# A change to a kernel

A Trainium2 kernel in Tile. Each change is traced through the code before it is run; then its result is given, and at the end why.

## The inputs

From the reference program:

~~~python
D_MODEL = 1024
BATCH = 1
SEQ = 512
DEPTH = 2
N_MIXERS = 2
N_RWKV_LAYERS = (DEPTH + 1) // 2
N_DSA_LAYERS = DEPTH // 2
N_META = 16
D_FF = 2816
NORM_EPS = 1e-6
HEAD_DIM = 64
ROPE_DIM = HEAD_DIM // 4
ROPE_THETA = 500000.0
RWKV_HEADS = D_MODEL // HEAD_DIM
D_DECAY_LORA = 64
D_AAA_LORA = 64
D_GATE_LORA = 160
RWKV_LN_EPS = 64e-5
ATT_HEADS = D_MODEL // HEAD_DIM
ATT_KV_HEADS = 4
ATT_GROUP = ATT_HEADS // ATT_KV_HEADS
IDX_HEADS = 8
IDX_DIM = 64
TOPK_MAX = 256
Q_BLOCK = 128
ATT_Q_W = ATT_HEADS * HEAD_DIM
ATT_KV_W = ATT_KV_HEADS * HEAD_DIM
IDX_Q_W = IDX_HEADS * IDX_DIM
ATT_SPLITS = (ATT_Q_W, ATT_Q_W + ATT_KV_W, ATT_Q_W + 2 * ATT_KV_W,
              ATT_Q_W + 2 * ATT_KV_W + IDX_Q_W, ATT_Q_W + 2 * ATT_KV_W + IDX_Q_W + IDX_DIM)
ATT_IN_W = ATT_Q_W + 2 * ATT_KV_W + IDX_Q_W + IDX_DIM + IDX_HEADS
kernel_name = "hybrid_rwkv7_dsa_macaron"
_drawn_inputs = setup_inputs
def setup_inputs(seed: int = 0) -> dict:
    key = jax.random.key(seed)
    ks = jax.random.split(key, 32)
    f32 = jnp.float32
    def nrm(k, shape, scale):
        return jax.random.normal(k, shape, f32) * scale
    D = D_MODEL
    A = N_RWKV_LAYERS
    S = N_DSA_LAYERS
    return {
        "x": nrm(ks[0], (BATCH, SEQ, D), 1.0),
        "meta": nrm(ks[1], (N_META, D), 1.0),
        "norm_g": 1.0 + nrm(ks[2], (DEPTH, 3, D), 0.02),
        "ffn_w_in": nrm(ks[3], (DEPTH, 2, D, 2 * D_FF), D ** -0.5),
        "ffn_w_out": nrm(ks[4], (DEPTH, 2, D_FF, D), D_FF ** -0.5),
        "rk_mix": jax.random.uniform(ks[5], (A, 6, D), f32),
        "rk_w_r": nrm(ks[6], (A, D, D), D ** -0.5),
        "rk_w_k": nrm(ks[7], (A, D, D), D ** -0.5),
        "rk_w_v": nrm(ks[8], (A, D, D), D ** -0.5),
        "rk_w_o": nrm(ks[9], (A, D, D), D ** -0.5),
        "rk_w0": -0.6 + nrm(ks[10], (A, D), 0.3),
        "rk_w1": nrm(ks[11], (A, D, D_DECAY_LORA), D ** -0.5),
        "rk_w2": nrm(ks[12], (A, D_DECAY_LORA, D), 0.1 * D_DECAY_LORA ** -0.5),
        "rk_a0": nrm(ks[13], (A, D), 0.1),
        "rk_a1": nrm(ks[14], (A, D, D_AAA_LORA), D ** -0.5),
        "rk_a2": nrm(ks[15], (A, D_AAA_LORA, D), 0.1 * D_AAA_LORA ** -0.5),
        "rk_g1": nrm(ks[16], (A, D, D_GATE_LORA), D ** -0.5),
        "rk_g2": nrm(ks[17], (A, D_GATE_LORA, D), D_GATE_LORA ** -0.5),
        "rk_k_k": 0.85 + nrm(ks[18], (A, D), 0.05),
        "rk_k_a": 1.0 + nrm(ks[19], (A, D), 0.05),
        "rk_r_k": nrm(ks[20], (A, RWKV_HEADS, HEAD_DIM), 0.1),
        "rk_lnx_g": 1.0 + nrm(ks[21], (A, D), 0.02),
        "rk_lnx_b": nrm(ks[22], (A, D), 0.02),
        "at_w_in": nrm(ks[23], (S, D, ATT_IN_W), D ** -0.5),
        "at_q_g": 1.0 + nrm(ks[24], (S, HEAD_DIM), 0.02),
        "at_k_g": 1.0 + nrm(ks[25], (S, HEAD_DIM), 0.02),
        "at_w_o": nrm(ks[26], (S, ATT_Q_W, D), ATT_Q_W ** -0.5),
    }
def setup_inputs(seed=0):
    import zlib
    import numpy as np
    out = dict(_drawn_inputs(seed))
    spreads = {}
    factors = {'rk_w1': 5.015,
     'rk_w2': 4.946,
     'rk_k_k': 5.362,
     'rk_lnx_g': 3.678,
     'rk_lnx_b': 3.611,
     'at_q_g': 8.0,
     'at_k_g': 8.0}
    for name, (base, spread) in spreads.items():
        noise = np.random.default_rng([zlib.crc32(name.encode()), seed]).standard_normal(out[name].shape)
        drawn = base * np.exp(spread * noise) if base else spread * noise
        out[name] = __import__('jax').numpy.asarray(drawn.astype(out[name].dtype))
    for name, factor in factors.items():
        out[name] = (out[name] * factor).astype(out[name].dtype)
    return out
~~~

## The kernel

This version passes the check below. Parts that the changes do not touch are left out, as marked.

~~~python
import math
from contextlib import ExitStack, contextmanager
import numpy as np
import concourse.bass as bass
import concourse.tile as tile
from concourse import mybir
from concourse._compat import with_exitstack
F32 = mybir.dt.float32
F32R = mybir.dt.float32r
I32 = mybir.dt.int32
AF = mybir.ActivationFunctionType
OP = mybir.AluOpType
AX = mybir.AxisListType
D = 1024
DT = 8
# ... lines 16 to 20 left out
A = (0, 272)
# ... lines 22 to 27 left out
CH = 32
# ... lines 29 to 48 left out
        tiles = []
# ... lines 50 to 59 left out
def proj_steps():
# ... lines 61 to 70 left out
    for step in rest + [("g1", d) for d in range(DT)]:
        s.append(step)
        done += 4 * len(step[3]) if step[0] == "d" else 2
# ... lines 74 to 76 left out
def proj_blocks():
    out = []
    for kind, *a in proj_steps():
        if kind == "d":
            out += [blk(a[0], d, m) for m in range(4 * a[1], 4 * a[1] + 4) for d in a[2]]
        elif kind == "lora":
            out.append(blk(a[0], a[1], 0))
        elif kind == "wa2":
            out.append(blk("wa2", 0, a[0]))
        elif kind == "g1":
# ... lines 87 to 118 left out
    (_, _, c0, c1), at = u[-1]
# ... lines 120 to 125 left out
        for (key, k, c0, c1), at in u:
# ... lines 127 to 129 left out
class Weights:
    def __init__(self, nc, pool, wall, units, raw_bufs, bufs, ahead):
        self.nc, self.pool, self.wall, self.units = nc, pool, wall, units
        self.raw_bufs, self.bufs, self.ahead = raw_bufs, bufs, ahead
        self.flat = [(u, p) for u, unit in enumerate(units) for p in unit]
# ... lines 135 to 145 left out
    def round(self, last):
        n = len(self.units)
        while self.nhi <= min(last, n - 1):
# ... lines 149 to 152 left out
            self.nc.scalar.activation(hi[:, :r.shape[1]], r, AF.Copy)
# ... lines 154 to 167 left out
    def take(self, piece):
        u, (p, at) = self.flat[self.pos]
# ... lines 170 to 174 left out
        s = slice(at, at + piece[3] - piece[2])
        return self.hi[u][:, s], self.lo[u][:, s]
class Clock:
# ... lines 178 to 189 left out
    def span(self, ap):
        row = ap.ap[0][0] or 1
        lo = ap.offset % row
        p = ap.offset // row
# ... lines 194 to 224 left out
        at = [self.when(engine, a, any(a is o for o in outs)) for a in aps]
# ... lines 226 to 255 left out
        self.engine, self.name, self.clock = engine, name, clock
# ... lines 257 to 293 left out
class Split:
# ... lines 295 to 298 left out
    def at(self, k, r):
        s = slice(r[0] - self.t0, r[1] - self.t0)
# ... lines 301 to 321 left out
def trunk(ctx, tc, wall, units, h0, vec, cstd, gqk, out, stop=None, gap=0.0, share=400.0, slack=200.0, fulls={}):
# ... lines 323 to 331 left out
    psum = ctx.enter_context(tile_pool("psum", space=bass.MemoryType.PSUM))
    dram = ctx.enter_context(tile_pool("dram", space=bass.MemoryType.DRAM))
# ... lines 334 to 338 left out
    load_h(A, 0, 2)
    W.load()
    W.load()
    load_h(A, 2, 4)
    W.load()
    load_h(A, 4, 8)
# ... lines 345 to 369 left out
    def bbank(tag="bg"):
        return psum.tile([128, 512], F32, name=tag, bufs={"bg": 3, "ry": 1}[tag])
    def mm3(p, w, x, first, last):
        nc.tensor.matmul(p, w[0], x[0], start=first, stop=False)
        nc.tensor.matmul(p, w[0], x[1], start=False, stop=False)
        nc.tensor.matmul(p, w[1], x[0], start=False, stop=last)
    def split(hi, lo, src):
        nc.scalar.activation(hi, src, AF.Copy)
# ... lines 378 to 385 left out
    class Norm:
# ... lines 387 to 403 left out
        def stat(self, r, keep=True):
# ... lines 405 to 409 left out
            p = bbank()
# ... lines 411 to 420 left out
            def spread():
                p = bbank()
                for j in range(nq):
                    nc.tensor.matmul(p[:, j * q:j * q + q], y[:, j:j + 1].to_broadcast([q, 128]), ident[:q, :q],
                                     start=True, stop=True)
                self.rstd[r] = p
                if keep:
                    self.rstd[r] = work.tile([128, 272], F32, name="rstd", bufs=2)
                    nc.scalar.activation(self.rstd[r][:, :n], p[:, :n], AF.Copy)
# ... lines 430 to 449 left out
        def gain(self, d, X, r):
            hi, lo = X.at(d, r)
            hs, g = h[:, d, r[0]:r[1]], col(self.gcol + d)
            nc.scalar.activation(hi, hs, AF.Copy, scale=g)
# ... lines 454 to 458 left out
    def residual(m, r, p, c):
        s = slice(*r)
        nc.vector.scalar_tensor_tensor(h[:, m, s], p, c, h[:, m, s], op0=OP.mult, op1=OP.add)
    def ffn(l, j, r, X, HID, nxt=None, done=None, groups=(0, 4), norm=None):
# ... lines 463 to 465 left out
        def gate_up(pg, pu, f):
# ... lines 467 to 478 left out
            lag.later(2, lambda: nc.scalar.activation(hi, t[:, :n], AF.Copy))
# ... lines 480 to 486 left out
        for g in range(*groups):
            f0, f1 = GROUPS[g]
            fs = list(range(f0, f1))
            if g == 0:
                tiles = [m for f in (0, 1) for m in (f, FT + f)]
                ps = [bank() for _ in tiles]
                for d in range(DT):
                    for m, p in zip(tiles, ps):
                        w, x = W.take(blk(win, d, m)), X.at(d, r)
                        yield p[:, :n], *w, *x
                        mm3(p[:, :n], w, x, d == 0, d == DT - 1)
# ... lines 498 to 506 left out
            for f in fs:
                ps = []
                for m in (f, FT + f):
                    ps.append(bbank() if g == 0 and f == 2 and (m == f or norm) else bank())
                    for d in range(DT):
                        w, x = W.take(blk(win, d, m)), X.at(d, r)
                        yield ps[-1][:, :n], *w, *x
                        mm3(ps[-1][:, :n], w, x, d == 0, d == DT - 1)
# ... lines 515 to 526 left out
            for i, (f, m) in enumerate(first_tiles(f0, f1)):
# ... lines 528 to 533 left out
                mm3(ps[m][:, :n], w, x, f == f0, f == f1 - 1)
# ... lines 535 to 538 left out
            for m in range(3, DT):
                p = bank()
                for f in range(f0, f1):
                    w, x = W.take(blk(wout, f, m)), HID.at(f - f0, r)
                    yield p[:, :n], *w, *x
                    mm3(p[:, :n], w, x, f == f0, f == f1 - 1)
# ... lines 545 to 552 left out
    def step(c):
# ... lines 554 to 558 left out
        elif isinstance(x, tuple):
            c.ready = clock.late(*x)
        elif x is not None:
            c.ready = max(c.ready, clock.t["tensor"] if x > 0 else 0.0) + x
        return x is not None
    def run(main, name=""):
        full = fulls.get(name, FULL.get(name, 3000.0))
        for need in main:
            stuck = []
            while need:
# ... lines 569 to 571 left out
                if not step(c):
# ... lines 573 to 575 left out
            while clock.t["tensor"] < end and max(clock.t["vector"], clock.t["scalar"]) < clock.t["tensor"] + full:
# ... lines 577 to 579 left out
                if not step(c):
                    stuck.append(c)
    def drain():
        stuck = []
        while chains:
            c = min((c for c in chains if c not in stuck), key=lambda c: c.ready)
            clock.t["tensor"] = max(clock.t["tensor"], c.ready)
            stuck = [] if step(c) else stuck + [c]
    def early(main, norm, r, at=12, X=None, start=0):
# ... lines 589 to 595 left out
        for i, c in enumerate(main):
            if i == at:
                spread = mine(norm.stat, r)
            elif i > at and spread and own.ready + gap < clock.t["tensor"]:
# ... lines 600 to 610 left out
    class Range:
        def __init__(self, r):
            self.r = r
            self.pad = 16 if r == A else 0
            self.n = r[1] - r[0] + self.pad
            self.nch = self.n // CH
            self.have = set()
            self.parts = [(0, 8, 32), (8, 9, 16)] if self.pad else [(0, 8, 32)]
            self.L, self.T = {}, {}
    hnlast = consts.tile([128, DT, 1], F32, name="hnlast")
    def chunks(ap):
        return ap.rearrange("p (c t) -> p c t", t=CH)
    def proj(R, norm, sp, core, XB):
        r, n, pad, nch = R.r, R.n, R.pad, R.nch
        n0 = n - pad
        hn2 = [core.tile([128, 4, 1 + 288], F32, name="ynat", bufs=2) for _ in range(2)]
        hn = [hn2[d // 4][:, d % 4] for d in range(DT)]
        for i in range(2):
            if pad:
                nc.gpsimd.memset(hn2[i][:, :, 0:1], 0.0)
                nc.gpsimd.memset(hn2[i][:, :, 1 + n0:1 + n], 0.0)
            else:
                nc.vector.tensor_copy(hn2[i][:, :, 0:1], hnlast[:, 4 * i:4 * i + 4])
        if r not in norm.rstd:
            spread = norm.stat(r)
            W.prefetch(1)
            spread()
        xx = [core.tile([128, 4, 288], F32, name="bu", bufs=2) for _ in range(2)]
        if pad:
            for i in range(2):
                nc.gpsimd.memset(xx[i][:, :, n0:n], 0.0)
        xm, late = {}, []
        def mix(i, d):
            x = work.tile([128, 288], F32, name="tb", bufs=4)
            nc.vector.scalar_tensor_tensor(x[:, :n], xx[d // 4][:, d % 4, :n], col(MIX + 8 * i + d),
                                           hn[d][:, 1:1 + n], op0=OP.mult, op1=OP.add)
            hi = sp.tile([128, 288], F32R, name="xm_hi", bufs=XB)
            lo = sp.tile([128, 288], F32R, name="xm_lo", bufs=XB)
            def make():
                nc.scalar.activation(hi[:, :n], x[:, :n], AF.Copy)
                nc.gpsimd.tensor_tensor(lo[:, :n], x[:, :n], hi[:, :n].bitcast(F32), op=OP.subtract)
                xm[i, d] = (hi[:, :n], lo[:, :n])
            if late:
                late.pop()()
            late.append(make)
        queue = [(i, d) for i in (2, 1, 4, 3, 0, 5) for d in range(DT)]
        free = [XB]
        def mixes(k):
            while k and queue and free[0]:
                i, d = queue.pop(0)
                if i == 2:
                    norm.apply(d, r, hn[d][:, 1:1 + n0])
                    nc.vector.tensor_sub(xx[d // 4][:, d % 4, :n0], hn[d][:, 0:n0], hn[d][:, 1:1 + n0])
                mix(i, d)
                if i == 2 and pad:
                    nc.vector.tensor_copy(hnlast[:, d], hn[d][:, n0:n0 + 1])
                free[0] -= 1
                k -= 1
        def need(i, d):
            while (i, d) not in xm:
                if free[0] and queue:
                    mixes(1)
                else:
                    late.pop()()
            return xm[i, d]
        R.AR = core.tile([128, DT, 9, 2, CH], F32, name="AR")
        R.BKV = core.tile([128, DT, 9, 3, CH], F32, name="BKV")
        pa_ = core.tile([128, 2, DT, 297], F32, name="gm")
        R.P = pa_[:, 0].rearrange("p m (c t) -> p m c t", t=33)
        R.a = pa_[:, 1]
        R.sg = core.tile([128, 2, 288], F32, name="sg")
        nc.gpsimd.memset(R.P[:, :, :, 0:1], 0.0)
        lhi = sp.tile([128, 288], F32R, name="lhi")
        llo = sp.tile([128, 288], F32R, name="llo")
        mixes(3)
        def evac(key, m, p):
            dst = R.AR[:, m, :nch, 1] if key == "wr" else R.BKV[:, m, :nch, 1 if key == "wk" else 2]
            nc.scalar.activation(dst, chunks(p), AF.Copy)
            R.have.add((key, m))
        def lora_end(p):
            lf = work.tile([128, 288], F32, name="ta")
            nc.scalar.activation(lf[0:64, :n], p[0:64, :n], AF.Tanh)
            nc.scalar.activation(lf[64:128, :n], p[64:128, :n], AF.Copy)
            split(lhi[:, :n], llo[:, :n], lf[:, :n])
# ... lines 695 to 703 stand in the diff
            nc.vector.tensor_tensor_scan(y, cst["reset"][:, :33 * nch], y, 0.0, op0=OP.mult, op1=OP.add)
        def powers(kind, i):
            ms = slice(4 * i, 4 * i + 4)
            if kind == "E":
                for m in range(4 * i, 4 * i + 4):
                    nc.scalar.activation(R.BKV[:, m, :nch, 0], R.P[:, m, :nch, 1:33], AF.Exp, bias=up, scale=EHALF)
            else:
                nc.scalar.activation(R.P[:, ms, :nch], R.P[:, ms, :nch], AF.Sigmoid, bias=down, scale=-EHALF)
                R.have |= {("P", m) for m in range(4 * i, 4 * i + 4)}
        mixof = {"wk": 2, "lw": 1, "la": 4, "wv": 3, "wr": 0}
        ps, pl, pg = {}, None, None
        for kind, *st in proj_steps():
            if kind == "d":
                key, g, ds = st
                if ds[0] == 0:
                    ps = [bank() for _ in range(4)]
                x = [need(mixof[key], d) for d in ds]
                mixes(len(ds))
                for m, p in enumerate(ps, 4 * g):
                    for d in ds:
                        w = W.take(blk(key, d, m))
                        yield p[:, :n], *w, *x[d - ds[0]]
                        mm3(p[:, :n], w, x[d - ds[0]], d == 0, d == DT - 1)
                    if ds[-1] == DT - 1:
                        evac(key, m, p[:, :n])
                free[0] += g * len(ds)
                mixes(g * len(ds))
                yield
            elif kind == "lora":
                key, d = st
                if pl is None:
                    pl = bbank("ry")
                mm3(pl[:, :n], W.take(blk(key, d, 0)), need(mixof[key], d), st == ["lw", 0], st == ["la", DT - 1])
                free[0] += 1
                mixes(1)
                if st == ["la", DT - 1]:
                    lora_end(pl)
                yield
            elif kind == "wa2":
                decay(st[0])
                yield
            elif kind in "EP":
                powers(kind, st[0])
            else:
                d = st[0]
                pg = pg or (bank(), bank())
                x = need(5, d)
                for m in range(2):
                    mm3(pg[m][:, :n], W.take(blk("g1", d, m)), x, d == 0, d == DT - 1)
                free[0] += 1
                mixes(1)
                if d == DT - 1:
                    for i, k in ((0, 128), (1, 64)):
                        sg = R.sg[:k, i, :n]
                        nc.scalar.activation(sg, pg[i][:k, :n], AF.Sigmoid)
                yield
        R.have.add("all")
    def prep(R, core):
        n, nch = R.n, R.nch
        q = 96 if R.pad else 128
        nq = n // q
        expand = core.tile([128, 1024], F32, name="prod")
        nc.sync.dma_start(expand[:16], cstd[:16, CST_EXPAND:])
        def pieces(m, p):
            k3 = R.BKV[:, m, :nch, 1]
            b3 = R.BKV[:, m, :nch, 0]
            a = R.a[:, m, :n]
            kk = work.tile([128, 288], F32, name="pa", bufs=1)[:, :n]
            t = work.tile([128, 288], F32, name="pb", bufs=1)[:, :n]
            kc, tk = chunks(kk), chunks(t)
            P = R.P[:, m, :nch, 1:33]
            nc.scalar.activation(t, a, AF.Identity, bias=col(OKA + m), scale=col(KA + m))
            nc.vector.scalar_tensor_tensor(kc, k3, col(KK + m), chunks(p[:, :n]), op0=OP.mult, op1=OP.mult)
            nc.vector.scalar_tensor_tensor(R.AR[:, m, :nch, 0], kc, -1.0, R.P[:, m, :nch, 0:32],
                                           op0=OP.mult, op1=OP.mult)
            nc.gpsimd.tensor_tensor(kk, kk, a, op=OP.mult)
            z = work.tile([128, 288], F32, name="pz", bufs=1)[:, :n]
            nc.vector.tensor_mul(chunks(z), P, b3)
            yield -500
            nc.vector.tensor_mul(tk, tk, k3)
            nc.vector.scalar_tensor_tensor(b3, chunks(z), 2.0, b3, op0=OP.subtract, op1=OP.mult)
            nc.scalar.activation(R.PC[:, :8, m, 0], R.P[:, m, :8, 32], AF.Copy, scale=math.exp(UP))
            if R.pad:
                nc.scalar.activation(R.PC[:, 8:9, m, 0], R.P[:, m, 8:9, 32 - R.pad], AF.Copy, scale=math.exp(UP))
            nc.vector.scalar_tensor_tensor(k3, tk, -1.0, b3, op0=OP.mult, op1=OP.mult)
            nc.vector.scalar_tensor_tensor(b3, kc, -1.0, b3, op0=OP.mult, op1=OP.mult)
            yield -500
        def squares(m):
            t = work.tile([128, 288], F32, name="pa" if m % 2 else "pb", bufs=1)[:, :n]
            nc.scalar.activation(chunks(t), R.BKV[:, m, :nch, 1], AF.Square, scale=col(KK + m))
            return t
        pss = bbank()
        pv = pss[:, :nq * 16].rearrange("p (q h) -> p q h", h=16)
        t = squares(0)
        for m in range(DT):
            nxt = squares(m + 1) if m < DT - 1 else None
            yield 0 if m else 3000
            for i in range(nq):
                nc.tensor.matmul(pv[:q, i, 2 * m:2 * m + 2], t[:, i * q:(i + 1) * q], cst["hsel"],
                                 start=True, stop=True)
            t = nxt
        ss = work.tile([128, 3, 16], F32, name="kss", bufs=1)[:q, :nq]
        rn = work.tile([128, 3, 16], F32, name="krn", bufs=1)[:q, :nq]
        nc.vector.tensor_scalar(ss, pv[:q], 1e-24, None, op0=OP.max)
        it = work.tile([128, 3, 16], I32, name="kri", bufs=1)[:q, :nq]
        a2 = work.tile([128, 3, 16], F32, name="kra", bufs=1)[:q, :nq]
        newton(rn, ss, it, a2)
        yield 0
        prt = bbank()
        for i in range(nq):
            nc.tensor.transpose(prt[:16, i * q:(i + 1) * q], rn[:, i], ident[:q, :q])
        rt = core.tile([128, 288], F32, name="rs")[:16]
        nc.scalar.activation(rt[:, :n], prt[:16, :n], AF.Copy)
        yield 0
        for m in range(DT + 1):
            if m < DT:
                while ("P", m) not in R.have:
                    yield None
                ahead = bbank()
                nc.tensor.matmul(ahead[:, :n], expand[:16, m * 128:(m + 1) * 128], rt[:, :n], start=True, stop=True)
            if m:
                yield from pieces(m - 1, p)
            p = ahead
        for m in range(DT):
            while ("wr", m) not in R.have:
                yield None
            r3 = R.AR[:, m, :nch, 1]
# ... lines 831 to 845 stand in the diff
                R.L[i], R.T[i] = (dram.tile([2, c1 - c0, 8, CH, CH], F32, name=f"{n}{c1 - c0}") for n in "LT")
                done = c0
            if c == c1 - 1 or c % 2 == 0:
                for par in range(2):
                    nc.gpsimd.dma_start(R.L[i][par, done - c0:c + 1 - c0].rearrange("c q s t -> s (c q) t"),
                                      R.G[64 * par:64 * par + 32, done:c + 1, :, 0:32]
                                      .rearrange("s c q t -> s (c q) t"))
                done = c + 1
            if c == c1 - 1:
                R.have.add(("L", i))
    def inverse(R, core):
        def load(i):
            c0, c1, nt = R.parts[i]
            k = 16 * (c1 - c0)
            if nt == CH:
                L = core.tile([128, CH, CH], F32, name="ynat", bufs=2)
            else:
                L = work.tile([128, 288], F32, name="pz", bufs=1)[:, :nt * nt].rearrange("p (s t) -> p s t", t=nt)
            nc.gpsimd.dma_start(L[:k], R.L[i].rearrange("p c q s t -> (p c q) s t")[:, :nt, :nt])
            return L
        def there(i):
            yield 5000
            R.have.add(("T", i))
        nxt = None
        for i, (c0, c1, nt) in enumerate(R.parts):
            while ("L", i) not in R.have:
                yield None
            L = nxt or load(i)
            k = 16 * (c1 - c0)
            pr = core.tile([128, 1024], F32, name="prod")
            if nt == CH:
                TT = core.tile([128, CH, CH], F32, name="ynat", bufs=2)
            else:
                TT = pr[:, 512:512 + nt * nt].rearrange("p (s t) -> p s t", t=nt)
            nc.gpsimd.memset(TT[:k], 0.0)
            nc.gpsimd.memset(TT[:k].rearrange("p s t -> p (s t)")[:, 0:nt * nt:nt + 1], 1.0)
            yield 5000
            ns = 0
            for t in range(nt - 1):
                a, b = t + 1, nt - 1 - t
                pv = pr[:k, :a * b].rearrange("p (a b) -> p a b", b=b)
                dst = TT[:k, 0:t + 1, t + 1:nt]
                nc.vector.tensor_tensor(pv, TT[:k, 0:t + 1, t:t + 1].to_broadcast([k, a, b]),
                                        L[:k, t:t + 1, t + 1:nt].to_broadcast([k, a, b]), op=OP.mult)
                nc.vector.tensor_add(dst, dst, pv)
                ns += 150 + 2.1 * a * b
                if ns > 500:
                    yield -500
                    ns = 0
            nxt = load(i + 1) if ("L", i + 1) in R.have else None
            nc.gpsimd.dma_start(R.T[i].rearrange("p c q s t -> (p c q) s t")[:, :nt, :nt], TT[:k])
            for n0, n1 in ((c0, c0 + 1), (c0 + 1, c1)):
                for par in range(2):
                    if n0 < n1:
                        nc.gpsimd.dma_start(R.G[64 * par:64 * par + nt, n0:n1, :, 0:nt]
                                          .rearrange("s c q t -> s (c q) t"),
                                          R.T[i][par, n0 - c0:n1 - c0, :, :nt, :nt].rearrange("c q s t -> s (c q) t"))
            beside(there(i))
        R.have.add("inverse")
    def scan(R, core, S):
        def tiles():
            bu = core.tile([128, 2, DT, 64], F32, name="bu", bufs=2)
            return bu[:, 0], bu[:, 1]
        def transposes(c, half, bkn, uv):
            ms = slice(4 * half, 4 * half + 4)
            yield "bg", R.BKV[:, ms, c]
            p = bbank()
# ... lines 913 to 922 stand in the diff
        ynat = None
        for c in range(R.nch):
            bkn, uv = nxt
            more = c + 1 < R.nch
            while ("T", next(i for i, x in enumerate(R.parts) if c < x[1])) not in R.have:
                yield None
# ... lines 929 to 938 stand in the diff
                                     start=False, stop=True, skip_group_check=True)
            rs = core.tile([128, DT, 64], F32, name="rs")
            nc.scalar.activation(rs[0:32], rv[0:32], AF.Copy)
            nc.vector.tensor_copy(rs[64:96], rv[64:96])
            if more:
                nxt = tiles()
                yield from transposes(c + 1, 0, *nxt)
            if c % 4 == 3 or not more:
                while "inverse" not in R.have:
                    yield None
                beside(bonus(R, c - c % 4, c % 4 + 1))
            yield "bg", rs
            u = bbank()
            u3 = u.rearrange("p (m i) -> p m i", i=64)
            for m in range(DT):
                for o in (0, 64):
                    nc.tensor.matmul(u3[o:o + 32, m], R.G[o:o + 32, c, m, 0:32], rs[o:o + 32, m],
                                     start=True, stop=True)
            nc.scalar.activation(uv[0:32], u3[0:32], AF.Copy)
# ... lines 958 to 986 stand in the diff
                if more:
                    beside(posts)
                else:
                    yield from posts
    def bonus(R, c0, k):
        n = CH * k
        def rk(m):
            both = work.tile([128, 288], F32, name="pb" if m % 4 else "pa", bufs=1)
            ts = both[:, :128], both[:, 128:256]
            for j, t in enumerate(ts):
                nc.gpsimd.tensor_tensor(chunks(t[:, :n]), R.AR[:, m + j, c0:c0 + k, 1],
                                        R.BKV[:, m + j, c0:c0 + k, 1], op=OP.mult)
                nc.scalar.activation(t[:, :n], t[:, :n], AF.Identity, scale=col(RK + m + j))
            return ts
        t = rk(0)
        for m in range(0, DT, 2):
            yield "bg", t[0][:, :n], t[1][:, :n]
            p = bbank()
            for j in range(2):
                nc.tensor.matmul(p[:, j * 128:j * 128 + n], bd, t[j][:, :n], start=True, stop=True)
            if m + 2 < DT:
                t = rk(m + 2)
            for j in range(2):
                nc.vector.tensor_tensor(R.AR[:, m + j, c0:c0 + k, 1], chunks(p[:, j * 128:j * 128 + n]),
                                        R.BKV[:, m + j, c0:c0 + k, 2], op=OP.mult)
        R.have.add(("bonus", c0))
    def post(R, core, y, c0, k):
        n = CH * k
        st = work.tile([128, 4, 16], F32, name="st", bufs=1)
        it = work.tile([128, 16], I32, name="sti", bufs=1)
        sq = core.tile([128, 16, 64], F32, name="prod")
        mu, va, rs, tt = (st[:n, i] for i in range(4))
        b3 = lambda ap: ap.unsqueeze(2).to_broadcast([n, 16, 64])
        nc.vector.tensor_reduce(mu, y[:n], axis=AX.X, op=OP.add)
        nc.vector.tensor_scalar(mu, mu, 1.0 / 64, None, op0=OP.mult)
        nc.vector.tensor_sub(y[:n], y[:n], b3(mu))
        nc.scalar.activation(sq[:n], y[:n], AF.Square)
        yield 0
        nc.vector.tensor_reduce(va, sq[:n], axis=AX.X, op=OP.add)
        nc.vector.tensor_scalar(va, va, 1.0 / 64, 64e-5, op0=OP.mult, op1=OP.add)
        newton(rs, va, it[:n], tt)
        yield 0
        nc.vector.tensor_mul(y[:n], y[:n], b3(rs))
        while ("bonus", c0) not in R.have:
            yield None
        yield 0
        for m0 in range(0, DT, 4):
            yield "bg", y[:n]
            p = bbank()
            pq = p.rearrange("p (m t) -> p m t", t=128)
            for m in range(m0, m0 + 4):
                nc.tensor.transpose(pq[:, m - m0, :n], y[:n].rearrange("p (m o) i -> p m (o i)", o=2)[:, m],
                                    ident[:n, :n])
            for m in range(m0, m0 + 4):
                z = R.AR[:, m, c0:c0 + k, 1]
                nc.vector.scalar_tensor_tensor(z, chunks(pq[:, m - m0, :n]), col(LNG + m), z,
                                               op0=OP.mult, op1=OP.add)
    def core_work(R, core, S):
        def first():
            while ("wk", DT - 1) not in R.have:
                yield None
            R.PC = core.tile([128, 9, DT, 1], F32, name="PC")
            yield from prep(R, core)
            while "all" not in R.have:
                yield None
            yield from lmat(R, core)
        def second():
            while ("L", 0) not in R.have:
                yield None
            yield from scan(R, core, S)
        beside(second(), first(), inverse(R, core))
    def outproj(R, sp, nxt):
        n, pad, r = R.n, R.pad, R.r
        shi = sp.tile([128, 2, 288], F32R, name="lhi")
        slo = sp.tile([128, 2, 288], F32R, name="llo")
        nc.gpsimd.memset(shi[64:128, 1].bitcast(F32), 0.0)
        nc.gpsimd.memset(slo[:, 1].bitcast(F32), 0.0)
        split(shi[:, 0, :n], slo[:, 0, :n], R.sg[:, 0, :n])
        nc.scalar.activation(shi[:64, 1, :n], R.sg[:64, 1, :n], AF.Copy)
        nc.scalar.activation(slo[:32, 1, :n], R.sg[:32, 1, :n], AF.Copy)
# ... lines 1067 to 1069 left out
        def gate(m):
            p = bbank()
            mm3(p[:, :n], W.take(blk("g2", 0, m)), (shi[:, 0, :n], slo[:, 0, :n]), True, False)
# ... lines 1073 to 1076 left out
            nc.vector.scalar_tensor_tensor(chunks(t[:, :n]), R.AR[:, m, :R.nch, 1], col(LNB + m),
# ... lines 1078 to 1089 left out
        for d in range(DT):
            if d + 3 < DT:
                gate(d + 3)
            for m in range(3):
                mm3(ps[m][:, :n], W.take(blk("wo", d, m)), xs[d], d == 0, d == DT - 1)
# ... lines 1095 to 1097 left out
        for m in range(3, DT):
            p = bank()
            for d in range(DT):
                mm3(p[:, :n], W.take(blk("wo", d, m)), xs[d], d == 0, d == DT - 1)
# ... lines 1102 to 1104 left out
    def first(main):
        for i, c in enumerate(main):
# ... lines 1107 to 1109 left out
    def ffn_stage(l, j, r, nxt, name, other=None):
        with tile_pool(name) as sp:
# ... lines 1112 to 1125 left out
    with tile_pool("core") as core:
        S = core.tile([128, DT, 64], F32, name="S")
        nc.gpsimd.memset(S, 0.0)
        RA, RB = Range(A), Range(B)
        ffn_stage(0, 0, A, norms[1], "f00a", other=(norms[0], B))
        core_work(RA, core, S)
        with tile_pool("pA") as sp:
# ... lines 1133 to 1135 left out
        with tile_pool("oA") as sp:
            run(early(outproj(RA, sp, norms[2]), norms[1], B))
        core_work(RB, core, S)
        with tile_pool("pB") as sp:
            run(early(proj(RB, norms[1], sp, core, 12), norms[2], A), "pB")
        ffn_stage(0, 1, A, norms[3], "f01a")
        drain()
        with tile_pool("oB") as sp:
            run(early(outproj(RB, sp, norms[2]), norms[3], A))
    xq = ctx.enter_context(tile_pool("xq"))
    hid = ctx.enter_context(tile_pool("hid"))
    at = ctx.enter_context(tile_pool("at"))
# ... lines 1148 to 1155 left out
    norms[3].to(x_of(A, "xa")(), A)
    run(early(ffn(1, 0, A, XS["xa"], hid_of(A), norms[4]), norms[2], B, X=x_of(B, "xb"), start=240))
    run(early(ffn(0, 1, B, XS["xb"], hid_of(B), norms[3]), norms[4], A, X=x_of(A, "xa"), start=240))
# ... lines 1159 to 1166 left out
    for q in ("cos", "sin"):
        turns[2, q] = cst[q].rearrange("p (i e) -> p i e", e=16)
        for w in range(2):
            turns[w, q] = at.tile([128, 5, 16], F32, name=f"{q}{w}")
            nc.vector.tensor_tensor(turns[w, q], turns[2, q], gb[:, w:w + 1, 0:16].to_broadcast([128, 5, 16]),
# ... lines 1172 to 1179 left out
    def rope(x, nh, k, i, which):
        xv = x.rearrange("p (h e) -> p h e", e=64)[:k, :, 0:16].rearrange("p h (a e) -> p h a e", e=8)
        cs_, sn = (turns[which, q][:k, None, i].rearrange("p o (a e) -> p o a e", e=8).to_broadcast([k, nh, 2, 8])
                   for q in ("cos", "sin"))
        t = work.tile([128, 288], F32, name="pa", bufs=1)
# ... lines 1185 to 1190 left out
    def idx(X, QI, toks):
        for g in range(2):
# ... lines 1193 to 1205 left out
            for i in tl:
                if not i:
                    nc.scalar.activation(QI[i][:16, 0:64], ps[i][:16, 0:64], AF.Copy)
                elif g == 0:
                    nc.scalar.activation(QI[i][:, 0:292], ps[i][:, :292], AF.Copy)
                else:
                    nc.scalar.activation(QI[i][:, 292:576], ps[i][:, 0:284], AF.Copy)
                    nc.scalar.activation(wi[:, i - 1], ps[i][:, 284:292], AF.Copy, scale=8 ** -0.5 * 64 ** -0.5)
    def idx_heads(i, QI):
# ... lines 1215 to 1219 left out
        yield "bg", q[:k]
        p = bbank()
        nc.tensor.transpose(p[:, :k], q[:k, kc:kc + 128], ident[:k, :k])
        nc.scalar.activation(kiT[:, TOK[i][0]:TOK[i][1]], p[:, :k], AF.Copy)
        if i:
            yield "bg", q
            p = bbank()
            pv = p.rearrange("p (m t) -> p m t", t=128)
            for m in range(4):
                nc.tensor.transpose(pv[:, m], q[:, 128 * m:128 * m + 128], ident)
            qiT[i - 1] = at.tile([128, 4, 128], F32, name=f"qiT{i % 2}")
            nc.scalar.activation(qiT[i - 1], pv, AF.Copy)
# ... lines 1232 to 1234 left out
    def select(i):
# ... lines 1236 to 1239 left out
        for c in range(4):
            for s in (slice(0, w), slice(w, Wd)):
                yield "bg", qiT[i][:, c], kiT[:, s]
                ps = [bbank()[:, :w] for _ in range(2)]
                for o in (0, 1):
                    half = slice(64 * o, 64 * o + 64)
                    nc.tensor.matmul(ps[o], qiT[i][half, c], kiT[half, s], start=True, stop=True)
# ... lines 1247 to 1267 left out
    def heads(g, xs):
# ... lines 1269 to 1276 left out
        for j, (i, x) in enumerate(xs.items()):
# ... lines 1278 to 1285 left out
        for j, (i, x) in enumerate(xs.items()):
            k = TOK[i][1] - TOK[i][0]
            xv = v3(x[:k, :64 * nh])
            nc.vector.tensor_tensor(xv, xv, rs[:k, j * nh:j * nh + nh].unsqueeze(2).to_broadcast([k, nh, 64]),
                                    op=OP.mult)
            rope(x[:, :64 * nh], nh, k, i, which)
            if g:
                yield "bg", x
                p = bbank()
                pv = p.rearrange("p (m t) -> p m t", t=128)
                for m in range(4):
                    nc.tensor.transpose(pv[:, m], x[:, 128 * m:128 * m + 128], ident)
                if i not in qT:
                    qT[i] = at.tile([128, DT, 128], F32, name=f"qT{i % 2}")
                nc.scalar.activation(qT[i][:, 4 * (g - 1):4 * g], pv, AF.Identity, scale=col(QG))
                if g == 2:
                    have.add(("q", i))
            else:
                kd = at.tile([128, 4, 2, 64], F32, name="kd", bufs=2)
                nc.vector.tensor_copy(kd[:k], xv[:, :, None, :].to_broadcast([k, 4, 2, 64]))
                yield "bg", kd[:k]
                p = bbank()
                pv = p.rearrange("p (m t) -> p m t", t=128)
                for m in range(4):
                    nc.tensor.transpose(pv[:, m, :k], kd[:k, m].rearrange("p a e -> p (a e)"), ident[:k, :k])
                nc.scalar.activation(kT[:, :, TOK[i][0]:TOK[i][1]], pv[:, :, :k], AF.Identity, scale=col(QG + 1))
    def kvq(X, toks):
        for g in range(3):
# ... lines 1314 to 1325 left out
            for i in tl:
                k = TOK[i][1] - TOK[i][0]
                xs[i] = at.tile([128, 512], F32, name="q", bufs=4) if g else at.tile([128, 256], F32, name="k", bufs=3)
                if g == 0:
                    nc.scalar.activation(V[:k, i], ps[i][:k, 256:512], AF.Copy)
                    nc.scalar.activation(xs[i][:k], ps[i][:k, 0:256], AF.Copy)
                else:
                    nc.scalar.activation(xs[i], ps[i], AF.Copy)
            hs.append(heads(g, xs))
    def attend(i, XO):
# ... lines 1336 to 1340 left out
        def logits(c):
# ... lines 1342 to 1347 left out
            for j, (s0, s1) in enumerate(sg):
                yield "bg", qT[i][:, c], kT[:, g, s0:s1]
                ps = [bbank()[:, :s1 - s0] for _ in range(2)]
                for o in (0, 1):
                    half = slice(64 * o, 64 * o + 64)
                    nc.tensor.matmul(ps[o], qT[i][half, c], kT[half, g, s0:s1], start=True, stop=True)
                for o in (0, 1):
                    nc.vector.tensor_tensor_reduce(out=pr[2 * c + o][:, s0:s1], in0=ps[o], in1=b[:, s0:s1],
# ... lines 1356 to 1367 left out
        def turn(hh):
# ... lines 1369 to 1371 left out
            for k0 in range(0, nb, 4):
                ks = range(k0, min(k0 + 4, nb))
                yield "bg", pr[hh][:, :Wd]
                p = bbank()
                pv = p.rearrange("p (m t) -> p m t", t=128)
                for kb in ks:
                    t0, t1 = TOK[kb]
                    nc.tensor.transpose(pv[:t1 - t0, kb - k0], pr[hh][:, t0:t1], ident)
                if k0 == 0:
                    nc.vector.tensor_copy(to[:16, 0], pv[:16, 0])
                    nc.scalar.activation(to[:, 1:len(ks)], pv[:, 1:len(ks)], AF.Copy)
                else:
                    nc.scalar.activation(to[:, k0:k0 + len(ks)], pv[:, :len(ks)], AF.Copy)
        def values(g):
            q, c0 = g // 2, 256 * (g % 2)
            yield "ry" if g % 2 == 0 else po[q][:, c0:c0 + 256], pt[g]
            if g % 2 == 0:
                po[q] = bbank("ry")
# ... lines 1390 to 1395 left out
            if g % 2:
                pv = po[q].rearrange("p (m t) -> p m t", t=128)
                s = slice(TOK[i][0] - XO.t0, TOK[i][1] - XO.t0)
                hi, lo = XO.hi[:, 4 * q:4 * q + 4, s], XO.lo[:, 4 * q:4 * q + 4, s]
                nc.scalar.activation(hi, pv, AF.Copy)
                nc.vector.tensor_sub(lo, pv, hi.bitcast(F32))
# ... lines 1402 to 1413 left out
    def ao(XO, r, nxt, X=None):
        for m in range(DT):
            p = bank()
            for d in range(DT):
                mm3(p[:, :256], W.take(blk("ao", d, m)), XO.at(d, r), d == 0, d == DT - 1)
# ... lines 1419 to 1446 left out
    def tiles_of(toks, name):
        t = xq.tile([128, 3, 640], F32, name=name)
        return {i: t[:, j] for j, i in enumerate(toks)}
# ... lines 1450 to 1516 left out
~~~

## The check

Each version is built for the chip and then run in the instruction-level simulator with its race detector on. The run must end, and the outputs must be finite and agree with the reference within bounds. A version can fail by a data race, a semaphore race, a deadlock, NaN or inf, wrong values, a read of memory that it has not written, or a refusal by the build. The simulator fills memory that was never written with NaN and refuses most reads of bytes that still belong to an earlier tile. Tile gives a tile its slot at its first write; tiles of one tag take their slots in the order in which the code first writes them, while other ready work may be reordered; a deadlock over slots is found when the kernel is built.

## Change 1, to the kernel above

~~~diff
--- before.py
+++ after.py
@@ -695,9 +695,9 @@
         def decay(m):
             w = W.take(blk("wa2", 0, m))
             pw, pa = bbank(), bbank()
-            for p, s0 in ((pw, 0), (pa, 64)):
-                s = slice(s0, s0 + 64)
-                mm3(p[:, :n], (w[0][s], w[1][s]), (lhi[s, :n], llo[s, :n]), True, True)
+            for i, (wi_, x) in enumerate(((w[0], lhi), (w[0], llo), (w[1], lhi))):
+                for p, s in ((pw, slice(0, 64)), (pa, slice(64, 128))):
+                    nc.tensor.matmul(p[:, :n], wi_[s], x[s, :n], start=i == 0, stop=i == 2)
             y = R.P[:, m].rearrange("p c t -> p (c t)")[:, :33 * nch]
             nc.scalar.activation(R.P[:, m, :nch, 1:33], chunks(pw[:, :n]), AF.Sigmoid, bias=col(W0 + m))
             nc.scalar.activation(R.a[:, m, :n], pa[:, :n], AF.Sigmoid, bias=col(A0 + m))
@@ -831,15 +831,16 @@
             nc.vector.tensor_mul(r3, r3, R.P[:, m, :nch, 1:33])
             if m % 2:
                 yield -500
+    QUARTERS = [(m, o, o if m < 4 else 64 - o) for m in (0, 1, 4, 2, 5, 3, 6, 7) for o in (0, 64)]
     def lmat(R, core):
         R.G = core.tile([128, 9, DT, 64], F32, name="gm")
         for c in range(R.nch):
             yield "bg", R.BKV[:, :, c], R.AR[:, :, c]
             p = bbank()
             pv = p.rearrange("p (m t) -> p m t", t=64)
-            for m in range(DT):
-                for s in (slice(0, 64), slice(64, 128)):
-                    nc.tensor.matmul(pv[s, m], R.BKV[s, m, c, 0:2], R.AR[s, m, c], start=True, stop=True)
+            for m, o, q in QUARTERS:
+                nc.tensor.matmul(pv[q:q + 64, m], R.BKV[o:o + 64, m, c, 0:2], R.AR[o:o + 64, m, c],
+                                 start=True, stop=True)
             nc.vector.tensor_mul(R.G[:, c], pv, mask[:, None, :].to_broadcast([128, DT, 64]))
             i, (c0, c1, _) = next(x for x in enumerate(R.parts) if c < x[1][1])
             if c == c0:
@@ -913,10 +914,10 @@
             pv = p.rearrange("p (m j) -> p m j", j=128)
             for m in range(4):
                 nc.tensor.transpose(pv[0:96, m], R.BKV[:, 4 * half + m, c], ident)
-            nc.scalar.activation(bkn[0:64, ms], pv[0:64, :, 0:64], AF.Copy)
-            nc.scalar.activation(bkn[64:128, ms], pv[0:64, :, 64:128], AF.Copy)
-            nc.scalar.activation(uv[32:64, ms], pv[64:96, :, 0:64], AF.Copy)
-            nc.scalar.activation(uv[96:128, ms], pv[64:96, :, 64:128], AF.Copy)
+            for o in (0, 64):
+                q = o if half == 0 else 64 - o
+                nc.scalar.activation(bkn[q:q + 64, ms], pv[0:64, :, o:o + 64], AF.Copy)
+                nc.scalar.activation(uv[q + 32:q + 64, ms], pv[64:96, :, o:o + 64], AF.Copy)
         nxt = tiles()
         for half in range(2):
             yield from transposes(0, half, *nxt)
@@ -929,10 +930,9 @@
             yield "ry", S, R.G[:, c], uv
             ry = bbank("ry")
             rv = ry.rearrange("p (m i) -> p m i", i=64)
-            for m in range(DT):
-                for o in (0, 64):
-                    nc.tensor.matmul(rv[o:o + 64, m], R.AR[o:o + 64, m, c], S[o:o + 64, m],
-                                     start=m == 0, stop=False, skip_group_check=True)
+            for m, o, q in QUARTERS:
+                nc.tensor.matmul(rv[q:q + 64, m], R.AR[o:o + 64, m, c], S[o:o + 64, m],
+                                 start=m == 0, stop=False, skip_group_check=True)
             for m in range(DT):
                 for o in (0, 64):
                     nc.tensor.matmul(rv[o:o + 32, m], R.G[o + 32:o + 64, c, m, 0:32], uv[o + 32:o + 64, m],
@@ -958,29 +958,32 @@
             nc.vector.tensor_copy(uv[64:96], u3[64:96])
             if more:
                 yield from transposes(c + 1, 1, *nxt)
-            for step in (0, 1) if more else (1, 0):
-                if step:
-                    yield ry, uv
-                    for m in range(DT):
-                        for o in (0, 64):
-                            nc.tensor.matmul(rv[o + 32:o + 64, m], R.G[o:o + 64, c, m, 32:64], uv[o:o + 64, m],
-                                             start=False, stop=True, skip_group_check=True)
-                elif more or R.r == A:
-                    yield "bg", bkn, uv
-                    sp_ = bbank()
-                    s3 = sp_.rearrange("p (m i) -> p m i", i=64)
-                    for m in range(DT):
-                        for o in (0, 64):
-                            nc.tensor.matmul(s3[o:o + 64, m], bkn[o:o + 64, m], uv[o:o + 64, m],
-                                             start=True, stop=True)
+            last_s = None
+            yield ry, uv
+            if more or R.r == A:
+                yield "bg", bkn, uv
+                sp_ = bbank()
+                s3 = sp_.rearrange("p (m i) -> p m i", i=64)
+                def last_s():
+                    for m, o, q in QUARTERS:
+                        nc.tensor.matmul(s3[o:o + 64, m], bkn[q:q + 64, m], uv[q:q + 64, m], start=True, stop=True)
                     nc.vector.tensor_add(S, S, s3)
                     nc.vector.tensor_mul(S, S, R.PC[:, c].to_broadcast([128, DT, 64]))
+            if more:
+                last_s()
+            for m in range(DT):
+                for o in (0, 64):
+                    nc.tensor.matmul(rv[o:o + 64, m], R.G[o:o + 64, c, m], uv[o:o + 64, m],
+                                     start=False, stop=True, skip_group_check=True)
+            if not more and last_s:
+                last_s()
             q = c % 4
             if q == 0:
                 ynat = core.tile([128, 16, 64], F32, name="ynat", bufs=2)
-            yv = ynat.rearrange("p (m o) i -> p m o i", o=2)
             for o in (0, 64):
-                nc.scalar.activation(yv[32 * q:32 * q + 32, :, o // 64], rv[o + 32:o + 64], AF.Copy)
+                yv = bass.AP(ynat.tensor, ynat.offset + o, [ynat.ap[0], [576 - 2 * o, 2], [128, 4], [1, 64]])
+                nc.scalar.activation(yv[32 * q:32 * q + 32], rv[o + 32:o + 64].rearrange("p (h m) i -> p h m i", h=2),
+                                     AF.Copy)
             yield 0
             if q == 3 or not more:
                 posts = post(R, core, ynat, c - q, q + 1)
~~~

### Trace

1. The hunks, in order.
- `decay`: the six matmuls into `pw` and `pa` (tag "bg") are interleaved; rows 0:64 feed `pw`, rows 64:128 feed `pa`.
- `QUARTERS`: triples (m, o, q), q = o for m < 4, q = 64 - o for m ≥ 4.
- `lmat`: output `pv[q:q + 64, m]`, so `R.G` has swapped halves for m ≥ 4.
- `transposes`: `bkn`, `uv` (tag "bu") get swapped halves for `half == 1`.
- First `rv` group (tag "ry"): output at q, operands at o.
- State update moves into `last_s`; the last `rv` group widens to 64 partitions and 64 columns of `R.G`.
- `yv` becomes a hand-built pattern over `ynat`.

2. `decay`. `pw` receives w0·lhi (start), w0·llo, w1·lhi (stop), the order of `mm3`; `pa` the same on rows 64:128. They come from two `bbank()` calls, and two live tiles never share a bank, so one start does not clear the other's bits and the two row tiles write different banks. Closed.

3. `QUARTERS` by hand: (0,0,0), (0,64,64), (1,0,0), (1,64,64), (4,0,64), (4,64,0), (2,0,0), (2,64,64), (5,0,64), (5,64,0), (3,0,0), (3,64,64), (6,0,64), (6,64,0), (7,0,64), (7,64,0). Every (m, q) pair appears once, so `pv`, `rv` and `s3` are fully written: 8 × 64 fp32 = 2 KiB, one bank.

4. Row tiles against quadrants. In the old `lmat`, row tile 0 wrote only partitions 0:64 and row tile 64 only 64:128. Now (1,64,64) reads rows 64:128 and writes partitions 64:128, columns 64:128; the next matmul (4,0,64) reads rows 0:64 and writes partitions 64:128, columns 256:320, in the same bank. These are different row tiles, back to back, in the same bank × quadrants 2 and 3. Likewise (4,64,0) is followed by (2,0,0): row tile 64 then row tile 0, both into partitions 0:64. Does anything separate them? The Trainium skill, "PSUM — Partial Sum Buffer", states that different row tiles may not access one bank at the same time, that software must synchronise them, and that two such writes of one tiling mode into one bank × quadrant raise the collision error. The Trainium skill, "TensorE: Matmul & The Clock Gate", states that matmuls start and end in program order but that matmuls on distinct row groups run concurrently, so queue order gives no exclusion. Tile gives two TensorE instructions queue order only. The columns are disjoint, so no data dependency links the pair, and the loop holds no other instruction. This is an unordered bank conflict on the first chunk, c = 0.

5. Does the passing code already hold that pattern, which would show the check tolerating it? The old second `rv` group reads `uv[o + 32:o + 64, m]` and writes `rv[o:o + 32, m]`; the old first group read rows o:o+64 and wrote `rv[o:o + 64, m]`. Each quadrant there is written from rows of its own half, and within each loop one quadrant has one row tile. At the boundary of the loops the last two matmuls are (7, 0) and (7, 64), followed by rows 32:64 into quadrant 0; those rows lie inside the 0:64 tile of (7, 0), so the array rows overlap. The passing code thus never puts disjoint row tiles into one quadrant, and elsewhere (`select`, `logits`) it gives each half its own bank. The pattern of step 4 is new.

6. The same conflict recurs. First `rv` group: (1,64,64) then (4,0,64), as above. `last_s`: output at o, operands at q: (1,64,64) has rows 64:128 into `s3[64:128]`, (4,0,64) rows 64:128 into `s3[0:64]`, (4,64,0) rows 0:64 into `s3[64:128]`; and (1,0,0) wrote `s3[0:64]` from rows 0:64 two instructions before (4,0,64). Disjoint row tiles share quadrants again.

7. Written-bits in `rv`. `start=m == 0` holds for (0,0,0) and (0,64,64) only, the first two, and they clear quadrants 0-1 and 2-3. Later matmuls find their columns clear and overwrite. The second and last groups accumulate. Sound.

8. Layout consistency. For m ≥ 4, `R.G[q:q+64]` holds the head of rows o. `mask` is applied to all 128 partitions; its definition is left out, and the old code used both halves alike. `R.L[i][par]`, the inverse and the reload into `R.G[64 * par:...]` work per (par, c, m) and preserve position. `uv` and `bkn` for half 1 land at q: o = 0 gives `bkn[64:128]`, `uv[96:128]`; o = 64 gives `bkn[0:64]`, `uv[32:64]`. The second `rv` group, `rs`, `u3` index all in the swapped layout, matching. `last_s` reads at q and writes at o, so `S` stays natural, matching `R.PC` and `R.AR[o:o + 64]`. Consistent.

9. Widened last group. `rv[o:o + 32]` now gains extra terms. Its readers, the copies into `rs`, come earlier in program order and Tile orders the write after them; only `rv[o + 32:o + 64]` is read afterwards, and it gets columns 32:64 of `R.G` as before. Operand `R.G[o:o + 64, c, m]` was wholly written by `tensor_mul(R.G[:, c], ...)`, then partly by the T reload. For c = 8 of range A, nt = 16 and the remaining entries hold masked products, finite. `uv[0:32]`, `uv[64:96]` come from `u3`, the rest from `transposes`. No unwritten read.

10. `yv`. Row of `ynat` is 16 × 64 = 1024; head slot (m, parity) sits at 128m + 64·parity. For o = 0: step 576; h = 0 gives 128m; h = 1 gives 576 + 128m' = 128(4 + m') + 64, the odd head, as partitions 0:64 hold for m ≥ 4. Top end 576 + 384 + 63 = 1023. For o = 64: offset 64, step 448; h = 0 gives 64 + 128m; h = 1 gives 512 + 128m', the even head. Top end 959. All 16 slots are covered, inside the row; dim 0 keeps the partition step. How the builder tracks a hand-built pattern over a pool tile is not shown and is not relied on.

11. `last_s` control. With `more`, it is always defined. On the last chunk of A it runs after the `rv` group; on the last chunk of B it is `None` and skipped, as before. One `bbank()` per trip as before, so slot use of "bg" is unchanged.

12. Weighing. The arithmetic and the indices hold throughout; no wrong value, NaN or unwritten read follows. The fault is the sharing of a bank × quadrant by disjoint row tiles, back to back with no wait, first in `lmat` at c = 0 between (1,64,64) and (4,0,64). A pass would need the detector to overlook that pair; a refusal of the hand-built `yv` is a lesser possibility. The forecast is a PSUM bank conflict reported as a data race.

Verdict before the run: it fails with a data race (chance of passing: 33 in 100).

### Result

The version failed with a data race.

~~~text
PsumBankConflict: PSUM bank conflict (core 0): PE WRITE(bg_4656) and the earlier PE WRITE(bg_4656) both use PSUM bank 6, partitions 64-95, and nothing orders them: the earlier instruction is PE instruction #2733 and engine PE is only synchronized with PE instructions through #2657. PSUM collision: two Tensor Engine matmuls from different row tiles (stationary operands at SBUF partitions 64 and 0, tiling mode 64x64) write the same PSUM bank quadrant (partitions 64-127 and 64-127) without ordering. The PE array runs different row tiles of one tiling mode concurrently; on trn2 this is NRT error 1004 (PSUM_COLLISION) at 4 or more fp32 columns per matmul and silently wrong sums at 1-2 columns.
Prior Instruction I-4660 :  PE Matmult out=[dt.float32@bg_4656_set+32832:[[512, 64], [1, 64]]] in=[dt.float32@AR_2584_set+295488:[[4608, 64], [1, 64]], dt.float32@BKV_2585_set+443232:[[6912, 64], [1, 64]]] start_tensor_calc=True stop_tensor_calc=True tile_size=(64, 64) tile_position=(64, 64) 
Current Instruction I-4661 :  PE Matmult wait:S[DVE_49]>=484 out=[dt.float32@bg_4656_set+33024:[[512, 64], [1, 64]]] in=[dt.float32@AR_2584_set+2304:[[4608, 64], [1, 64]], dt.float32@BKV_2585_set+3456:[[6912, 64], [1, 64]]] start_tensor_calc=True stop_tensor_calc=True tile_size=(64, 64) tile_position=(0, 64) 
~~~

## Why change 1 failed

Another version passed the same check. Against the failing version (the hunks that bear on the fault; 2 others are left out):

~~~diff
--- before.py
+++ after.py
@@ -831,16 +831,15 @@
             nc.vector.tensor_mul(r3, r3, R.P[:, m, :nch, 1:33])
             if m % 2:
                 yield -500
-    QUARTERS = [(m, o, o if m < 4 else 64 - o) for m in (0, 1, 4, 2, 5, 3, 6, 7) for o in (0, 64)]
     def lmat(R, core):
         R.G = core.tile([128, 9, DT, 64], F32, name="gm")
         for c in range(R.nch):
             yield "bg", R.BKV[:, :, c], R.AR[:, :, c]
             p = bbank()
             pv = p.rearrange("p (m t) -> p m t", t=64)
-            for m, o, q in QUARTERS:
-                nc.tensor.matmul(pv[q:q + 64, m], R.BKV[o:o + 64, m, c, 0:2], R.AR[o:o + 64, m, c],
-                                 start=True, stop=True)
+            for m in range(DT):
+                for s in (slice(0, 64), slice(64, 128)):
+                    nc.tensor.matmul(pv[s, m], R.BKV[s, m, c, 0:2], R.AR[s, m, c], start=True, stop=True)
             nc.vector.tensor_mul(R.G[:, c], pv, mask[:, None, :].to_broadcast([128, DT, 64]))
             i, (c0, c1, _) = next(x for x in enumerate(R.parts) if c < x[1][1])
             if c == c0:
@@ -930,9 +929,10 @@
             yield "ry", S, R.G[:, c], uv
             ry = bbank("ry")
             rv = ry.rearrange("p (m i) -> p m i", i=64)
-            for m, o, q in QUARTERS:
-                nc.tensor.matmul(rv[q:q + 64, m], R.AR[o:o + 64, m, c], S[o:o + 64, m],
-                                 start=m == 0, stop=False, skip_group_check=True)
+            for m in range(DT):
+                for o in (0, 64):
+                    nc.tensor.matmul(rv[o:o + 64, m], R.AR[o:o + 64, m, c], S[o:o + 64, m],
+                                     start=m == 0, stop=False, skip_group_check=True)
             for m in range(DT):
                 for o in (0, 64):
                     nc.tensor.matmul(rv[o:o + 32, m], R.G[o + 32:o + 64, c, m, 0:32], uv[o + 32:o + 64, m],
@@ -958,32 +958,31 @@
             nc.vector.tensor_copy(uv[64:96], u3[64:96])
             if more:
                 yield from transposes(c + 1, 1, *nxt)
-            last_s = None
             yield ry, uv
-            if more or R.r == A:
-                yield "bg", bkn, uv
+            def state():
                 sp_ = bbank()
                 s3 = sp_.rearrange("p (m i) -> p m i", i=64)
-                def last_s():
-                    for m, o, q in QUARTERS:
-                        nc.tensor.matmul(s3[o:o + 64, m], bkn[q:q + 64, m], uv[q:q + 64, m], start=True, stop=True)
-                    nc.vector.tensor_add(S, S, s3)
-                    nc.vector.tensor_mul(S, S, R.PC[:, c].to_broadcast([128, DT, 64]))
+                for m in range(DT):
+                    for o in (0, 64):
+                        nc.tensor.matmul(s3[o:o + 64, m], bkn[o:o + 64, m], uv[o:o + 64, m], start=True, stop=True)
+                nc.vector.tensor_add(S, S, s3)
+                nc.vector.tensor_mul(S, S, R.PC[:, c].to_broadcast([128, DT, 64]))
             if more:
-                last_s()
+                yield "bg", bkn, uv
+                state()
             for m in range(DT):
                 for o in (0, 64):
                     nc.tensor.matmul(rv[o:o + 64, m], R.G[o:o + 64, c, m], uv[o:o + 64, m],
                                      start=False, stop=True, skip_group_check=True)
-            if not more and last_s:
-                last_s()
+            if not more and R.r == A:
+                yield "bg", bkn, uv
+                state()
             q = c % 4
             if q == 0:
                 ynat = core.tile([128, 16, 64], F32, name="ynat", bufs=2)
+            yv = ynat.rearrange("p (m o) i -> p m o i", o=2)
             for o in (0, 64):
-                yv = bass.AP(ynat.tensor, ynat.offset + o, [ynat.ap[0], [576 - 2 * o, 2], [128, 4], [1, 64]])
-                nc.scalar.activation(yv[32 * q:32 * q + 32], rv[o + 32:o + 64].rearrange("p (h m) i -> p h m i", h=2),
-                                     AF.Copy)
+                nc.scalar.activation(yv[32 * q:32 * q + 32, :, o // 64], rv[o + 32:o + 64], AF.Copy)
             yield 0
             if q == 3 or not more:
                 posts = post(R, core, ynat, c - q, q + 1)
~~~

`QUARTERS` sends the output of `lmat` to `pv[q:q + 64, m]` with q = 64 - o for m ≥ 4, while the operands stay at rows o. Its fourth and fifth entries, (1,64,64) and (4,0,64), are the reported pair. I-4660 has offset 32832 = 64·512 + 64: partition 64, column 64, tile (64, 64). I-4661 has 33024 = 64·512 + 256: partition 64, column 256, tile (0, 64). Its `AR` offset 2304 = 4·576 gives m = 4 at partition 0. The columns are disjoint, so no data dependency links the two, and I-4661 waits only on a DVE semaphore.

The rule comes from the message and from the Trainium skill, "PSUM — Partial Sum Buffer", which agree: different row tiles of one tiling mode run concurrently and may not write one bank × quadrant unsynchronised. At 64 columns per matmul a chip would raise error 1004, so the harm is real.

The passing version returns to `pv[s, m]` with operands at `s`, so each quadrant in that loop has one row tile. That cures the fault. The first `rv` group and the state update, whose conflict was not reached in this run, get the same cure, with output and operands both at `o`.

The trace in hindsight. Step 4 decided it: it named (1,64,64) followed by (4,0,64), partitions 64:128, columns 64:128 and 256:320, which the message confirms. Step 8 rested on the left-out definition of `mask`, and its layout claims for the swapped halves were not run to an output. Step 10's doubt about the hand-built `yv` is settled only in that the build did not refuse it; its values were not run. The repeats named in step 6 are absent from the passing version. That version keeps the widened last `rv` group, which agrees with step 9 in the simulator. Whether it keeps the interleaved `decay` of step 2 is not shown, since two hunks are left out.

To carry over. When a change moves the output partitions of a matmul with fewer than 128 rows away from its operands' partitions, list row tile and output quadrant for every matmul into that PSUM tile. Two row tiles of one tiling mode writing one bank × quadrant need separate banks, or a wait or an explicit drain between them, even at disjoint columns; or each quadrant gets one row tile, as in the passing version.
